# A change to a kernel

A Trainium2 kernel in raw Bass. Each change is traced through the code before it is run; then its result is given, and at the end why.

## The inputs

From the reference program:

~~~python
D_MODEL = 1024
BATCH = 1
SEQ = 256
DEPTH = 1
DEC_BATCH = 1
DEC_SEQ = 64
PAST_LEN = 128
CHUNK = 64
GLA_HEADS = 4
GLA_DK = D_MODEL // 2 // GLA_HEADS
GLA_DV = D_MODEL // GLA_HEADS
GLA_RANK = 16
GLA_GATE_NORM = 16.0
GLA_NORM_EPS = 1e-5
RWKV_HEAD = 64
RWKV_DIM = D_MODEL
RWKV_HEADS = RWKV_DIM // RWKV_HEAD
RWKV_W_RANK = 64
RWKV_A_RANK = 64
RWKV_G_RANK = 128
RWKV_GN_EPS = 64e-5
SSM_INNER = 2 * D_MODEL
SSM_HEADDIM = 64
SSM_HEADS = SSM_INNER // SSM_HEADDIM
SSM_GROUPS = 4
SSM_STATE = 128
SSM_CONV = 4
SSM_CONV_DIM = SSM_INNER + 2 * SSM_GROUPS * SSM_STATE
SSM_NORM_EPS = 1e-5
N_EXPERTS = 64
TOP_K = 8
N_EXPERT_GROUPS = 8
TOPK_GROUPS = 4
D_EXPERT = D_MODEL // 4
D_SHARED = D_EXPERT
ROUTED_SCALE = 2.5
MOE_BLOCK = 256
DN_ALPHA = (2.0 * DEPTH) ** 0.25
DN_BETA = (8.0 * DEPTH) ** -0.25
LN_EPS = 1e-5
N_GATE = 3 * D_MODEL
GLA_PROJ = 2 * GLA_HEADS * GLA_DK + 2 * GLA_HEADS * GLA_DV + GLA_RANK
SSM_PROJ = SSM_INNER + SSM_CONV_DIM + SSM_HEADS
~~~

The reference program's inputs, by name, type and shape:

~~~text
x_prompt: float32 [1, 256, 1024]
x_sample: float32 [1, 64, 1024]
state_gla: float32 [1, 1, 4, 128, 256]
state_rwkv: float32 [1, 1, 16, 64, 64]
state_rwkv_shift: float32 [1, 1, 1, 3328]
state_ssm: float32 [1, 1, 32, 64, 128]
state_ssm_conv: float32 [1, 1, 3, 3072]
ln_in_g: float32 [1024]
ln_in_b: float32 [1024]
w_in: float32 [1, 1024, 14640]
gla_wa2: float32 [1, 16, 512]
gla_ba: float32 [1, 512]
gla_norm_g: float32 [1, 256]
gla_wo: float32 [1, 1024, 1024]
rwkv_mu: float32 [1, 3328]
rwkv_w0: float32 [1, 1024]
rwkv_w2: float32 [1, 64, 1024]
rwkv_a0: float32 [1, 1024]
rwkv_a2: float32 [1, 64, 1024]
rwkv_g2: float32 [1, 128, 1024]
rwkv_k_k: float32 [1, 1024]
rwkv_k_a: float32 [1, 1024]
rwkv_r_k: float32 [1, 16, 64]
rwkv_ln_g: float32 [1, 1024]
rwkv_ln_b: float32 [1, 1024]
rwkv_wo: float32 [1, 1024, 1024]
ssm_conv_w: float32 [1, 4, 3072]
ssm_conv_b: float32 [1, 3072]
ssm_dt_bias: float32 [1, 32]
ssm_a_log: float32 [1, 32]
ssm_d: float32 [1, 32]
ssm_norm_g: float32 [1, 2048]
ssm_wo: float32 [1, 2048, 1024]
w_out: float32 [1, 1024, 1024]
ln1_g: float32 [1, 1024]
ln1_b: float32 [1, 1024]
w_router: float32 [1, 1024, 64]
router_bias: float32 [1, 64]
exp_w1: float32 [1, 64, 1024, 256]
exp_w3: float32 [1, 64, 1024, 256]
exp_w2: float32 [1, 64, 256, 1024]
sh_w1: float32 [1, 1024, 256]
sh_w3: float32 [1, 1024, 256]
sh_w2: float32 [1, 256, 1024]
ln2_g: float32 [1, 1024]
ln2_b: float32 [1, 1024]
~~~

## The kernel

This version passes the check below. Parts that the changes do not touch are left out, as marked.

~~~python
import concourse.bass as bass
from concourse import mybir
from contextlib import ExitStack
FP32 = mybir.dt.float32
I32 = mybir.dt.int32
ALU = mybir.AluOpType
ACT = mybir.ActivationFunctionType
AX = mybir.AxisListType
D = 1024
KT = D // 128
NTOK = 320
TT3 = 3
# ... lines 13 to 48 left out
V_BA, V_GNG, V_CW, V_CB, V_SNG, V_DSK, V_DTB, V_ALOG, V_TOK8 = 82, 86, 88, 184, 208, 224, 240, 241, 242
NV = 245
C_ID, C_ONE, C_BLK, C_M2, C_ML, C_E, C_RST, C_LH, C_PM, C_SEL, C_TRI, C_IOTA = (
    0, 128, 256, 384, 512, 576, 640, 1152, 1280, 1296, 1328, 1456)
NC = 1456 + NTOK
DECAY = 0.6065306597126334
GLA_SCALE = 128 ** -0.5
ALPHA = 2.0 ** 0.25
NE, TOPK, NG, DE = 64, 8, 8, 256
CAP = 64
# ... lines 59 to 66 stand in the diff
MERGE_BANKS = ((0, 1, 2, 2), (3, 5, 4, 4))
def hybrid_layer(nc, io):
    ctx = ExitStack()
    with ctx:
        sems = {}
        def sem(name):
            if name not in sems:
                sems[name] = ctx.enter_context(nc.semaphore(name))
            return sems[name]
        ut = nc.dram_tensor("projected", (NT, 128, NCH, CW), FP32, kind="Internal").ap()
        token_rows = nc.dram_tensor("token_rows", (NTOK, D), FP32, kind="Internal").ap()
        slots = nc.dram_tensor("expert_rows", (SLOTS, D), FP32, kind="Internal").ap()
        PS = ctx.enter_context(nc.psum_tensor("PS", [128, 8, 512], FP32))
        def sb(name, *shape):
            return ctx.enter_context(nc.sbuf_tensor(name, [128, *shape], FP32))
        CON = sb("constants", NC)
        VEC = sb("feature_vectors", NV)
        HISTS = sb("history", NT, 2, HIST)
        H0 = sb("h0", TT3, D)
        H0T = sb("h0T", KT, NTOK)
        REGION = sb("region", 53100 - (NC + NV + NT * 6 + TT3 * D + KT * NTOK))
# ... lines 88 to 101 left out
        def shaped(v, *shape):
            names = "abcd"[:len(shape)]
            if len(shape) <= 1:
                return v
            return v.rearrange(f"p ({' '.join(names)}) -> p {' '.join(names)}",
                               **{k: s for k, s in zip(names[1:], shape[1:])})
# ... lines 108 to 111 left out
        def head(ap, h):
            return ap[64 * h:64 * h + 64]
# ... lines 114 to 123 left out
        def banks(b, k, *shape):
            v = PS[:, b:b + k, :].rearrange("p b n -> p (b n)")
            return shaped(v, *shape)
# ... lines 127 to 154 left out
        EARLY = shaped(REGION[:, early_base:early_base + RING * KT * 128], RING, KT, 128)
# ... lines 156 to 189 left out
        slot = [[REGION[:, (2 * r + i) * 6144:(2 * r + i) * 6144 + 6144] for i in range(2)] for r in range(3)]
        W13 = [[v[:, 0:4096] for v in pair] for pair in slot]
        W2 = [[v[:, 4096:6144] for v in pair] for pair in slot]
# ... lines 193 to 199 left out
        OH, XE, Y, ACC = take(2, 3, 128), take(KT, 128), take(2, D), take(3, D)
        PLACE, INFO, SIL, GA = take(3, NE), take(3, 2 * NE), take(256), take(4)
        acc_end = 36864 + 768 + KT * 128 + 2 * D + 3 * D + 3 * NE + 6 * NE + 256
        TKI, BN2, MV2, RS2 = take(2), take(3, 2, 6), take(3, 2), take(3)
        CNT, FLAGW, EPS, ROOT_MEAN = take(1), take(1), take(1), take(1)
        BN1, MV1, RS1 = BN2, MV2, RS2
        assert at[0] <= REGION.shape[1], at[0]
        LN1 = Y
        LN2H = shaped(XE.rearrange("p a b -> p (a b)"), 2, 512)
        at[0] = 36864
        WRT, RB, SCO, CHO, TIE3 = take(KT, NE), take(NE), take(3, NE), take(3, NE), take(3, NE)
        SBI, CTOT = take(3, NE), take(NE)
        TOP, GSC, GM, CNT3 = take(3, NG, 8), take(3, 8), take(3, 8), take(3)
        assert at[0] <= 36864 + 768 + 1024
        HF = HISTS.rearrange("p a b c -> p (a b c)")
        TRK = shaped(HF[:, 0:192], 3, NE)
        HID, HIDT = HF[:, 0:256], shaped(HF[:, 256:512], 2, 128)
        HT = H0T.rearrange("p a b -> p (a b)")
        SHID, LN2 = shaped(HT[:, 0:2 * NTOK], 2, NTOK), shaped(HT[:, 0:2 * D], 2, D)
# ... lines 219 to 254 left out
        SKIP = 4096
# ... lines 256 to 269 left out
        def mixer_loads(q):
            return (NT + RING - 1 - q) // RING + 6
# ... lines 272 to 280 left out
        LNB = shaped(REGION[:, lnb_base:lnb_base + 2 * D], 2, D)
        BN = shaped(REGION[:, mixer_base + 2 * D:mixer_base + 2 * D + 36], 3, 2, 6)
        MV = shaped(REGION[:, mixer_base + 2 * D + 36:mixer_base + 2 * D + 42], 3, 2)
        RS = REGION[:, mixer_base + 2 * D + 42:mixer_base + 2 * D + 45]
# ... lines 285 to 293 left out
        def _(sp):
            x = io['x'].rearrange("t p d -> p t d")
            sp.dma_start(H0[:, 0, :], x[:, 0, :]).then_inc(sem("x_first_or_halves_in"), 16)
            sp.dma_start(H0[:, 1, :], x[:, 1, :]).then_inc(sem("x_rest_or_shared_in"), 16)
            sp.dma_start(H0[0:64, 2, :], x[0:64, 2, :]).then_inc(sem("x_last_or_values_or_router_in"), 16)
            def weights(m, i, first=False):
# ... lines 300 to 302 left out
                sp.dma_start(WR[:, i, :, :], io['w_in'][TILE[n], :, :, :]).then_inc(sem(f"weights_in{i}"), 16)
            for i in range(RING):
                nc.sync.sem_inc(sem(f"weights_in{i}"), FIRST_IN - 16)
                weights(0, i, first=True)
            sp.dma_start(CON[:, 128:], io['consts'][:, 128:]).then_inc(sem("consts_in_or_rows_kept"), 16)
            sp.dma_start(VEC[:, :], io['vecs']).then_inc(sem("vectors_in"), 16)
            sp.dma_start(HISTS[:, :, :, :], io['hist']).then_inc(sem("vectors_in"), 16)
            def paired(p):
                ring, a = pair_weights(p)
                for k in range(2):
# ... lines 313 to 315 left out
                    landed = f"early_in_or_rows_in{a + k}" if ring is EARLY else f"weights_in{a + k}"
                    sp.dma_start(ring[:, a + k, :, :], io['w_in'][TILE[n], :, :, :]).then_inc(sem(landed), 16)
# ... lines 318 to 324 stand in the diff
            sp.dma_start(G2, io['small_w'][:, 2 * D:3 * D]).then_inc(sem("small_w_in"), 16)
            def paired_out(p):
# ... lines 327 to 337 left out
            def first_rows(a, e, landed):
                sp.dma_start(USS[:, 0, a:e], ut[a:e, :, 0, HIST:CW].rearrange("t p w -> p t w")).then_inc(sem(landed), 16)
# ... lines 340 to 369 left out
            def state_out(s):
                sp.wait_ge(sem("rw_state"), NPC + 1 + s)
                sp.dma_start(io['out_rwkv'][s], SS).then_inc(sem("state_out"), 16)
# ... lines 373 to 377 left out
            for s in range(2):
                sp.dma_start(io['out_shift'][s], SHO[:, s]).then_inc(sem("last_rows_out"), 16)
# ... lines 380 to 388 left out
            sp.dma_start(SS, io['st_rwkv']).then_inc(sem("state_in"), 16)
# ... lines 390 to 406 left out
            for s in range(2):
                sp.dma_start(io['out_conv'][s], CVO[:, s]).then_inc(sem("last_rows_out"), 16)
# ... lines 409 to 426 left out
            sp.dma_start(io['out_ssm'][0], SN).then_inc(sem("state_out"), 16)
            sp.wait_ge(sem("state_out"), 48)
            sp.dma_start(SN, io['st_ssm']).then_inc(sem("state_in"), 16)
# ... lines 430 to 432 left out
            sp.dma_start(io['out_ssm'][1], SN).then_inc(sem("state_out"), 16)
            weights((N_GLA - 1) // RING, (N_GLA - 1) % RING)
            sp.wait_ge(sem("phase_over"), ENG * 3)
            sp.dma_start(WA2, io['small_w'][:, 3 * D:3 * D + 512]).then_inc(sem("small_w_in"), 16)
            for i in range(RING):
                sp.wait_ge(sem(f"store_done{i}"), 16 * ((T_GATE - 1 - i) // RING + 2))
            def gla_rows(c):
                landed = gla_in(c)[0]
                sp.wait_ge(sem("rows_free"), max(c - 1, 0) + (NCH + 2))
                sp.dma_start(UAS[c % 2], ut[T_MISC, :, c, HIST:CW]).then_inc(sem(landed), 16)
                sp.wait_ge(sem("gate_silu"), max(c - 1, 0) + NCH)
                sp.dma_start(UGS[c % 2], ut[T_GLA:T_GLA + 24, :, c, HIST:CW].rearrange("t p w -> p t w")).then_inc(sem(landed), 16)
# ... lines 445 to 447 left out
            def gla_out(s):
                sp.wait_ge(sem("gl_state"), (NPC if s == 0 else NCH) + 1)
                sp.dma_start(io['out_gla'][s], SG).then_inc(sem("state_out"), 16)
# ... lines 451 to 457 left out
            def mixer_weights(d, q, done):
                sp.wait_ge(sem("tile_done"), done)
                sp.dma_start(WR[:, q, :, :], io['wo'][d, q, :, :, :]).then_inc(sem(f"weights_in{q}"), 16)
            def load_unit(u, done):
                d, q = unit_feature(u)
                ring, slots_of, _ = unit_weights(u)
                for k, i in enumerate(slots_of):
                    sp.wait_ge(sem("tile_done"), done[k])
                    sp.dma_start(ring[:, i, :, :], io['wo'][d + k, q, :, :, :]).then_inc(sem(unit_in(u, i)[0]), 16)
# ... lines 467 to 469 left out
            sp.dma_start(SG, io['st_gla']).then_inc(sem("state_in"), 16)
            for u in range(2):
                load_unit(u, (NT, NT))
# ... lines 473 to 479 stand in the diff
                sp.wait_ge(sem(f"store_done{i}"), 16 * ((NT + RING - 1 - i) // RING + 1))
            def gates(d, p):
# ... lines 482 to 493 left out
            for u in range(4, UNITS):
                if u == 8:
                    sp.wait_ge(sem("tile_done"), freed(5))
                    sp.dma_start(WOUT, io['w_out']).then_inc(sem("w_out_in"), 16)
# ... lines 498 to 501 left out
                    gates(u, u % 2)
            sp.wait_ge(sem("tile_done"), freed(UNITS - 1))
# ... lines 504 to 530 stand in the diff
            def rows_in(k):
                t = k // 2
                if k < 4:
# ... lines 534 to 538 left out
            sp.wait_ge(sem("rows_out"), SENT + 2)
            for k in range(4):
                if k == 3:
                    sp.wait_ge(sem("pair_done"), SENT + 1)
# ... lines 543 to 549 stand in the diff
                sp.wait_ge(sem("cleared"), 1)
                for a in range(SLOTS // 128):
                    sp.dma_start(slots[a * 128:a * 128 + 128, :], ROWS[0][:, 0, :]).then_inc(sem("slots_zero"), 16)
                sp.wait_ge(sem("slots_zero"), 16 * (SLOTS // 128) * 2)
                with sp.Fori(0, NP) as m:
                    sp.wait_ge(sem("pair_done"), m * (NBLK - 1) + NP)
                    for i in range(2):
                        up_weights(m * 2 + i, 0, i)
                        down_weights(m * 2 + i, 0, i)
                sp.wait_ge(sem("pair_done"), NP * NBLK)
                sp.wait_ge(sem("rows_out"), NP * NBLK + 2)
                for k in range(6):
                    rows_in(k)
            for t in range(2):
                sp.wait_ge(sem("scaled"), t + 1)
                sp.dma_start(io['out_y'][t], ACC[:, t, :]).then_inc(sem("y_out"), 16)
            sp.wait_ge(sem("scaled"), TT3)
            for h in range(2):
                sp.dma_start(io['out_y'][2, 0:64, 512 * h:512 * h + 512], head(ACC, h)[:, 2, 0:512]).then_inc(sem("y_out"), 16)
            sp.wait_ge(sem("y_out"), 16 * (TT3 + 1))
        @block.tensor
        def _(pe):
            mm, turned = nc.tensor.matmul, nc.tensor.transpose
            def project_part(m, i, ks):
                n = m * RING + i
                if ks[0] == 0:
                    pe.wait_ge(sem(f"weights_in{i}"), max((m + 1) * 16, FIRST_IN))
# ... lines 577 to 583 left out
            def project_pair(m, p):
# ... lines 585 to 588 left out
                X, Z, W = (quad_sum(3 * u + x) for x in range(3))
# ... lines 590 to 595 left out
                for i in (a, b):
                    if p < 2:
                        pe.wait_ge(sem(f"early_in_or_rows_in{i}"), m * 16 + 16)
                    else:
                        pe.wait_ge(sem(f"weights_in{i}"), m * 16 + (FIRST_IN + 16))
# ... lines 601 to 635 left out
            pe.wait_ge(sem("consts_in_or_rows_kept"), 16)
# ... lines 637 to 929 left out
            def merge_part(d, q, b):
                pe.wait_ge(sem(f"weights_in{q}"), d * 16 + 16 * ((NT + RING - 1 - q) // RING + 1))
# ... lines 932 to 939 left out
            def merge_unit(u):
                p, q = PAIRS + u, UNIT_ORDER[u % 4]
                ring, (a, b), _ = unit_weights(u)
                X, Z, W = (PS[:, 3 * (u % 2) + x, 0:160] for x in range(3))
# ... lines 944 to 1014 left out
            pe.wait_ge(sem("x_rest_or_shared_in"), 32)
# ... lines 1016 to 1026 left out
            last.then_inc(sem("shared_hid"), 1)
            pe.wait_ge(sem("chosen"), 1)
            for t in range(TT3):
                for u in range(t + 1):
                    last = mm(PS[:, 3, t * NE:t * NE + NE], TRI if u == t else ONE, CHO[:, u, :], start=(u == 0), stop=(u == t))
# ... lines 1032 to 1048 stand in the diff
                if h == 0:
                    pe.wait_ge(sem("onehot"), n + 1)
                    pe.wait_ge(sem("x_left"), n + 1)
                for k in range(4):
                    for t in range(2):
                        last = mm(bank(h, 4, 128)[:, k], H0[:, t, (4 * h + k) * 128:(4 * h + k) * 128 + 128], OH[:, p, t, :],
# ... lines 1055 to 1061 left out
                else:
# ... lines 1063 to 1065 left out
                    else:
                        for i in range(2):
                            for t in range(TT3):
                                last = mm(PS[tiles(i), 4, 0:2], OH[:, p, t, tiles(i)], INFO[:, t, 4 * m + 2 * i:4 * m + 2 * i + 2],
                                          start=(t == 0), stop=(t == TT3 - 1))
                    if not sent:
                        for i in range(2):
                            for t in range(TT3):
                                w = 128 if t < 2 else 64
# ... lines 1075 to 1090 stand in the diff
                    last = turned(PS[:, 3, f * 128:f * 128 + 128], HID[:, f * 128:f * 128 + 128], ID)
                last.then_inc(sem("hid_turned"), 1)
            def down(n, r, loads):
                pe.wait_ge(sem("hidt_ready"), n + 1)
                pe.wait_ge(sem(DOWN_IN[r]), loads * 32 + DOWN_BASE[r])
                pe.wait_ge(sem("y_left"), n + 1)
                pe.wait_ge(sem("y_right"), n + 1)
# ... lines 1098 to 1122 left out
            def fetched_half(n, h):
                if h == 0:
                    pe.wait_ge(sem("x_left"), n + 1)
                    pe.wait_ge(sem("fetched"), 16 * (FETCHED.index(n) + 1))
                rows = XR[FETCHED.index(n) % 2]
# ... lines 1128 to 1130 left out
            def rows_half(n, h):
                if n in FETCHED:
                    fetched_half(n, h)
# ... lines 1134 to 1151 stand in the diff
            for t in range(2):
                combine(t, 0)
            turn(n)
            down(n, n % 3, n // 3 + 1)
            combine(2, 0)
            pe.wait_ge(sem("y_right"), NP + 1)
            combine(0, 1, (1,))
            pe.wait_ge(sem("y_left"), NP + 1)
# ... lines 1160 to 1172 left out
            for k in range(4):
                for h in range(2):
                    last = mm(head(PS, h)[:, back[2][h], :], E, ROWS[4][:, k, h * 512:h * 512 + 512], start=False, stop=(k == 3))
            last.then_inc(sem("tokens"), 1)
            more = overflowed(pe)
            with pe.If(more > 0):
                pe.wait_ge(sem("added"), 4)
                with pe.Fori(0, NP) as m:
                    for b in range(NBLK - 1):
# ... lines 1182 to 1188 stand in the diff
                for t in range(TT3):
                    last = add_kept(t, True, True)
                last.then_inc(sem("tokens"), 1)
        @block.scalar
        def _(act):
            def a_(out, in_, f, **kw):
                return nc.scalar.activation(out, in_, f, **kw)
            act.dma_start(ID, io['consts'][:, C_ID:C_ID + 128]).then_inc(sem("ident_in"), 16)
            act.dma_start(GBR, io['lnv'][0:2, :].rearrange("r (k f) -> (r k) f", f=128)).then_inc(sem("ident_in"), 16)
# ... lines 1198 to 1203 left out
            for t in range(TT3):
# ... lines 1205 to 1212 left out
                if t == 0:
                    nc.scalar.sem_inc(sem("tile_moved"), 2)
            act.wait_ge(sem("vectors_in"), 32)
            for i in range(RING):
                nc.scalar.sem_inc(sem(f"store_done{i}"), 16)
# ... lines 1218 to 1261 left out
            for p in range(PAIRS):
                X, Z, W = (quad_sum(3 * (p % 2) + x) for x in range(3))
# ... lines 1264 to 1348 left out
            nc.scalar.sem_inc(sem("ss_bcs"), 1)
# ... lines 1350 to 1438 left out
            for u in range(UNITS):
                X, Z, W = (PS[:, 3 * (u % 2) + x, 0:160] for x in range(3))
# ... lines 1441 to 1471 left out
            act.wait_ge(sem("shared_hid"), 1)
            a_(SHID, PS[:, 4:6, 0:NTOK], ACT.Silu)
            act.drain().then_inc(sem("shared_silu"), 1)
            nc.scalar.sem_inc(sem("x_left"), 1)
            def x_step(n):
                act.wait_ge(sem("x_half"), n + 1)
# ... lines 1478 to 1484 stand in the diff
                act.wait_ge(sem("hid_turned"), n + 1)
                a_(HIDT, bank(3, 2, 128, n=256), ACT.Copy)
                act.drain().then_inc(sem("hidt_ready"), 1)
            def y_step(n, p):
                act.wait_ge(sem("pair_done"), n + 1)
                act.wait_ge(sem("rows_out"), n + 1)
                g = n % 4 if isinstance(n, int) else p
                a_(Y[:, p, 512:D], PS[:, 6, :], ACT.Copy, scale=GA[:, g:g + 1])
                act.drain().then_inc(sem("y_right"), 1)
                if isinstance(n, int) and n >= NP - 2:
                    a_(Y[:, p, 0:512], PS[:, 5, :], ACT.Copy, scale=GA[:, g:g + 1])
# ... lines 1496 to 1504 stand in the diff
            for n in range(NP):
                steady(n, n % 2, n + 1 < NP)
            with act.If(more > 0):
                with act.Fori(0, NP) as m:
                    for b in range(NBLK - 1):
                        n = m * (NBLK - 1) + (NP + b)
                        x_step(n)
# ... lines 1512 to 1517 left out
            first, spare = PS[:, 0:2, :], shaped(Y[:, 0, :], 2, 512)
            a_(spare, first, ACT.Copy, scale=1.0 / D, accum_out=MV2[:, 0, 0:1])
            act.drain()
            a_(ROOT_MEAN, MV2[:, 0, 0:1], ACT.Copy, scale=1.0 / 32)
            act.drain()
# ... lines 1523 to 1529 stand in the diff
            for t in (1, 2):
                act.wait_ge(sem("ln_var"), 2 * TT3 + t)
                rstd(t)
        @block.vector
        def _(dve):
            def tt(out, a, b, op):
                return dve.tensor_tensor(out, a, b, op)
            def ts(out, a, s1, s2, op0, op1=None):
                return dve.tensor_scalar(out, a, s1, s2, op0, op1) if op1 is not None else \
                    dve.tensor_scalar(out, a, s1, s2, op0)
            def stt(out, a, s, b, op0, op1):
                return dve.scalar_tensor_tensor(out=out, in0=a, scalar=s, in1=b, op0=op0, op1=op1)
            mul, add, sub, mx = ALU.mult, ALU.add, ALU.subtract, ALU.max
            def layer_norm(X, t, g, b, n_ln, BN=BN, MV=MV, RS=RS, w=128, eps=1e-5):
                X, BN, MV, RS, g, b = X[0:w], BN[0:w], MV[0:w], RS[0:w], g[0:w], b[0:w]
# ... lines 1545 to 1585 left out
            dve.wait_ge(sem("x_rest_or_shared_in"), 16)
# ... lines 1587 to 1604 left out
            nc.vector.sem_inc(sem("token_sums"), 1)
# ... lines 1606 to 1608 left out
            nc.vector.sem_inc(sem("quads_out"), 2)
# ... lines 1610 to 1617 left out
            def quads(p):
                u, a, b = p % 2, 2 * (p % 2), 2 * (p % 2) + 1
                X, Z, W = (quad_sum(3 * u + x) for x in range(3))
# ... lines 1621 to 1645 left out
            nc.vector.sem_inc(sem("rw_state"), 1)
            dve.wait_ge(sem("consts_in_or_rows_kept"), 16)
            b = [bank(k, 8, L) for k in range(6)]
            rows = lambda c, k: USS[:, c % 2, 8 * k:8 * k + 8]
            def convolve(n):
# ... lines 1651 to 1660 left out
                nc.vector.sem_inc(sem(f"store_done{i}"), 16)
# ... lines 1662 to 1834 left out
            nc.vector.sem_inc(sem("ss_z_free"), 1)
# ... lines 1836 to 1859 left out
            def ssm(c):
# ... lines 1861 to 1896 left out
                nc.vector.sem_inc(sem("ss_z_free"), 1)
# ... lines 1898 to 1923 left out
            nc.vector.sem_inc(sem("rows_free"), 1)
            nc.vector.sem_inc(sem("gl_out"), 1)
            def gla(c):
# ... lines 1927 to 1950 left out
                nc.vector.sem_inc(sem("rows_free"), 1)
# ... lines 1952 to 2016 left out
            def unit_out(u):
                p, (d, q) = PAIRS + u, unit_feature(u)
                X, Z, W = (PS[:, 3 * (u % 2) + x, 0:160] for x in range(3))
# ... lines 2020 to 2042 left out
                if q == UNIT_ORDER[3]:
                    nc.vector.sem_inc(sem("merged"), 2)
            for u in range(UNITS):
# ... lines 2046 to 2052 stand in the diff
                dve.wait_ge(sem("w_out_done"), TT3 - t)
                if t == 2:
                    for h in range(2):
                        stt(H0[0:64, 2, 512 * h:512 * h + 512], head(H0, h)[:, 2, 512 * h:512 * h + 512], ALPHA,
                            head(PS, h)[:, 6 + h, :], mul, add)
                else:
                    stt(H0[:, t, :], H0[:, t, :], ALPHA, banks(2 * t, 2, D), mul, add)
# ... lines 2060 to 2064 left out
                nc.vector.sem_inc(sem("h_ready"), 1)
            def wide(ap, n):
                return ap.to_broadcast([128, TT3, n])
# ... lines 2068 to 2099 left out
            for t in range(TT3):
                s3 = SBI[:, t].rearrange("p (g k) -> p g k", k=8)
                tt(s3, s3, GM[:, t].unsqueeze(2).to_broadcast([128, NG, 8]), add)
            dve.drain()
            for t in range(TT3):
                dve.max(TOP[:, t, 0, :], SBI[:, t])
            dve.drain()
            choose(CHO, SBI, TOP[:, :, 0, 7:8], TOPK, TIE3, TRK, NE)
# ... lines 2108 to 2144 stand in the diff
                    for i in range(2):
# ... lines 2146 to 2172 stand in the diff
                        e = 2 * FETCHED[k] + i
                        ts(OHF[:, t, 64 * i:64 * i + 64], CON[:, C_IOTA:C_IOTA + CAP], PLACE[:, t, e:e + 1], None, ALU.is_equal)
                dve.drain().then_inc(sem("score_room_or_fetch_onehot"), 1)
            def fetch_index(k):
                dve.wait_ge(sem("affine_turned_or_fetch_info"), k + 2)
                dve.tensor_copy(GAF[:, k:k + 1], PS[:, 4, 4:5])
                ts(IDXF[:, k:k + 1], PS[:, 4, 5:6], float(SKIP), None, add)
                ts(TOKF[:, k:k + 1], PS[:, 4, 6:7], 0.125, float(SKIP), mul, add)
                dve.drain().then_inc(sem("zeroed_or_fetch_index"), 1)
            def x_step(n, p, sent=True, more=False):
                dve.wait_ge(sem("x_done"), n + 1)
                if more:
                    dve.wait_ge(sem("rows_out"), n + 1)
                elif n > 3:
                    dve.wait_ge(sem("rows_out"), n - 1)
                g = p if more else n % 4
                dve.tensor_copy(XE[:, 4:8], bank(1, 4, 128))
                if not more and n in FETCHED:
                    k = FETCHED.index(n)
                    dve.tensor_copy(GA[:, g:g + 1], GAF[:, k:k + 1])
                    dve.drain().then_inc(sem("x_right"), 1)
                    return
                if more:
                    for i in range(2):
                        q = slice(64 * i, 64 * i + 64)
                        dve.tensor_copy(GA[q, p:p + 1], PS[q, 4, 2 * i:2 * i + 1])
                        ts(IDX[q, p:p + 1], PS[q, 4, 2 * i + 1:2 * i + 2], float(SKIP), None, add)
                    dve.drain().then_inc(sem("x_right"), 1)
                    return
                dve.tensor_copy(GA[:, g:g + 1], PS[:, 4, 0:1])
                if sent:
                    ts(IDX[:, g:g + 1], PS[:, 4, 1:2], float(SKIP), None, add)
                else:
                    ts(TKI[:, p:p + 1], PS[:, 4, 2:3], 0.125, None, mul)
                dve.drain().then_inc(sem("x_right"), 1)
# ... lines 2208 to 2211 left out
            def y_step(n, p):
                dve.wait_ge(sem("pair_done"), n + 1)
                g = p
                if isinstance(n, int):
                    dve.wait_ge(sem("rows_out"), n + 1)
                    g = n % 4
                ts(Y[:, p, 0:512], PS[:, 5, :], GA[:, g:g + 1], None, mul)
                dve.drain().then_inc(sem("y_left"), 1)
# ... lines 2220 to 2247 left out
            more = overflowed(dve)
            x_step(0, 0)
            for n in range(NP):
# ... lines 2251 to 2256 stand in the diff
                    nc.vector.sem_inc(sem("onehot"), 1)
                elif n + 2 < NP:
                    onehot(n + 2, n % 2, 0)
                if 0 < n <= len(FETCHED):
                    fetch_index(n - 1)
                if n < len(FETCHED):
# ... lines 2263 to 2282 left out
            with dve.If(more > 0):
# ... lines 2284 to 2289 left out
                with dve.Fori(0, NP) as m:
                    for b in range(NBLK - 1):
                        n = m * (NBLK - 1) + (NP + b)
                        onehot(m, b % 2, b + 1)
                        x_step(n, b % 2, True, True)
                        hid_step(n)
                        y_step(n, b % 2)
                for k in range(6):
                    dve.wait_ge(sem(f"early_in_or_rows_in{k}"), rows_landed(k) + 16 if k < 4 else 16)
# ... lines 2299 to 2305 stand in the diff
                g, b = (LN2[:, k:k + 1, :].rearrange("p o (a b) -> p (o a) b", b=512) if t < 2 else LN2H[:, k:k + 1, :]
                        for k in range(2))
# ... lines 2308 to 2330 left out
        def _(pool):
            ptt, mul, add, sub = pool.tensor_tensor, ALU.mult, ALU.add, ALU.subtract
            flat = lambda x: x.rearrange("p a b -> p (a b)")
            def weight_sums(p):
# ... lines 2335 to 2339 left out
                for i in (a, b):
                    if ring is EARLY:
                        pool.wait_ge(sem(f"early_in_or_rows_in{i}"), p // 4 * 16 + 16)
                    else:
                        pool.wait_ge(sem(f"weights_in{i}"), p // 4 * 16 + FIRST_IN + 16)
# ... lines 2345 to 2353 left out
            def keep_rows(t, k):
                w = 128 if t < 2 else 64
                ptt(H0[0:w, t, :], H0[0:w, t, :], LNB[0:w, k, :], add if k else mul)
                pool.drain()
            kept_rows = [(t, k) for k in range(2) for t in range(TT3)]
            for p in range(PAIRS):
# ... lines 2360 to 2366 stand in the diff
            nc.gpsimd.sem_inc(sem("rows_free"), 1)
            def front_squares(c):
# ... lines 2369 to 2439 left out
            nc.gpsimd.sem_inc(sem("token_sums"), 1)
            for q, done in ((2, NT + 5), (3, NT + 7), (1, NT + 8)):
# ... lines 2442 to 2447 left out
                nc.gpsimd.sem_inc(sem("token_sums"), 1)
            last_slot = pool.to_reg(SLOTS - 1)
            def scatter(m, p, n):
                pool.wait_ge(sem("y_left"), n + 2)
                pool.wait_ge(sem("y_right"), n + 2)
                nc.gpsimd.sem_inc(sem("rows_taken"), 1)
                fetched = isinstance(n, int) and n in FETCHED
# ... lines 2455 to 2460 left out
                nc.gpsimd.sem_inc(sem("rows_out"), 1)
            pool.wait_ge(sem("slots_zero"), 16 * (SLOTS // 128))
            def fetch_rows(k):
                pool.wait_ge(sem("zeroed_or_fetch_index"), k + 2)
                if k > 0:
                    pool.wait_ge(sem("fetched"), 16 * k)
                if k > 1:
                    pool.wait_ge(sem("x_done"), FETCHED[k - 2] + 1)
                pool.indirect_dma_start(XR[k % 2], None, token_rows[:, :], bass.IndirectOffsetOnAxis(ap=TOKF[:, k:k + 1], axis=0),
                                        bounds_check=NTOK - 1, oob_is_err=False).then_inc(sem("fetched"), 16)
            pool.wait_ge(sem("consts_in_or_rows_kept"), 16 + 16 * TT3)
# ... lines 2472 to 2475 left out
            more = overflowed(pool)
            with pool.If(more > 0):
                pool.wait_ge(sem("tokens"), TT3)
                nc.gpsimd.sem_inc(sem("rows_out"), 2)
# ... lines 2480 to 2585 left out
def kernel(**inputs):
# ... lines 2587 to 2592 left out
    io = {k: nc.dram_tensor(k, v.shape, _mybir.dt.from_np(v.dtype), kind="ExternalInput").ap() for k, v in a.items()}
    for n, s in _OUTS:
        io['out_' + n] = nc.dram_tensor('out_' + n, s, _mybir.dt.float32, kind="ExternalOutput").ap()
# ... lines 2596 to 2608 left out
~~~

## The check

Each version is built for the chip and then run in the instruction-level simulator with its race detector on. The run must end, and the outputs must be finite and agree with the reference within bounds. A version can fail by a data race, a semaphore race, a deadlock, NaN or inf, wrong values, a read of memory that it has not written, or a refusal by the build. The simulator fills memory that was never written with NaN and refuses most reads of bytes that still belong to an earlier tile. The race detector takes semaphore waits and drains, with what follows from them, as order. Queue order serves between TensorE's matmuls and transposes, except in the row-tile case below; on another engine it does not order a compute instruction's write after an earlier compute instruction's read, whatever the distance. It also counts as data races, when nothing orders them, two engines on one PSUM bank and 32-partition quadrant, reads included; two matmuls from different row tiles of one tiling mode into one bank and quadrant; and two Pool instructions in which different Q7 cores both read or both write the same 16 partitions, the cores being counted from each operand's start partition. A wait on an engine's compute instruction covers its earlier compute instructions. Most reads of SBUF or PSUM bytes last written under another tensor's name are refused, padding included.

## Change 1, to the kernel above

~~~diff
--- before.py
+++ after.py
@@ -59,8 +59,8 @@
 NP = NE // 2
 SENT = NP - 2
 NBLK = NTOK // CAP
-FETCHED = (4, 5, 6, 7, 8, 12, 18, 24)
-FETCH_RUNS = ((0, 5), (5, 8))
+FETCHED = (4, 5, 6, 7, 8, 9, 12, 18, 24)
+FETCH_RUNS = ((0, 6), (6, 9))
 SLOTS = NTOK * TOPK
 MIX_ORDER = (0, 2, 3, 1)
 STEP_ORDER = (0, 2, 1, 3)
@@ -318,7 +318,7 @@
             for p in range(2):
                 paired(p)
             for k in range(2):
-                sp.dma_start(LNB[:, k, :], io['lnv'][k:k + 1, :].to_broadcast([128, D])).then_inc(sem("ln_in"), 16)
+                sp.dma_start(LNB[:, k, :], io['lnv'][k:k + 1, :].to_broadcast([128, D])).then_inc(sem("ln_or_shared_in"), 16)
             for k in range(2):
                 sp.dma_start(LORA[64 * k:64 * k + 64], io['small_w'][64 * k:64 * k + 64, k * D:k * D + D]
                              ).then_inc(sem("small_w_in"), 16)
@@ -473,7 +473,7 @@
             for k, q in enumerate(MIX_ORDER[:3]):
                 mixer_weights(1, q, NT + 1 + k)
             for k in range(2):
-                sp.dma_start(LN1[:, k, :], io['lnv'][2 + k:3 + k, :].to_broadcast([128, D])).then_inc(sem("ln_in"), 16)
+                sp.dma_start(LN1[:, k, :], io['lnv'][2 + k:3 + k, :].to_broadcast([128, D])).then_inc(sem("ln_or_shared_in"), 16)
             gla_out(1)
             sp.wait_ge(sem("phase_over"), ENG * 4)
             for i in range(RING):
@@ -504,27 +504,35 @@
             sp.dma_start(WRT, io['w_router']).then_inc(sem("x_last_or_values_or_router_in"), 16)
             sp.dma_start(RB, io['router_bias'].to_broadcast([128, NE])).then_inc(sem("x_last_or_values_or_router_in"), 16)
             sp.wait_ge(sem("merged"), 8)
-            sp.dma_start(slot[1][1], io['moe_w'][NE, :, :]).then_inc(sem("x_rest_or_shared_in"), 16)
+            sp.dma_start(W13[1][1], io['moe_w'][NE, :, 0:4096]).then_inc(sem("x_rest_or_shared_in"), 16)
             def up_weights(e, r, i):
                 sp.dma_start(W13[r][i], io['moe_w'][e, :, 0:4096]).then_inc(sem(f"weights_in{r}"), 16)
             def down_weights(e, r, i):
                 sp.dma_start(W2[r][i], io['moe_w'][e, :, 4096:6144]).then_inc(sem(DOWN_IN[r]), 16)
-            for e in (0, 1, 2, 4, 5, 3):
+            def up_half(e, r, i, h):
+                sp.dma_start(W13[r][i][:, 2048 * h:2048 * h + 2048],
+                             io['moe_w'][e, :, 2048 * h:2048 * h + 2048]).then_inc(sem(f"weights_in{r}"), 16)
+            for e in (0, 1, 2, 4, 5):
                 if e == 4:
                     sp.wait_ge(sem("w_out_done"), TT3)
-                if e == 3:
+                if e == 5:
                     sp.wait_ge(sem("h_ready"), 2 * TT3)
-                    for t in range(TT3):
-                        w = 128 if t < 2 else 64
-                        sp.dma_start(token_rows[t * 128:t * 128 + w, :], H0[0:w, t, :]).then_inc(sem("consts_in_or_rows_kept"), 16)
-                    sp.wait_ge(sem("shared_used"), 1)
+                    sp.dma_start(Y.rearrange("p a b -> p (a b)"), io['moe_w'][NE, :, 4096:6144]
+                                 ).then_inc(sem("ln_or_shared_in"), 16)
                 up_weights(e, e // 2, e % 2)
                 down_weights(e, e // 2, e % 2)
+            for t in range(TT3):
+                w = 128 if t < 2 else 64
+                sp.dma_start(token_rows[t * 128:t * 128 + w, :], H0[0:w, t, :]).then_inc(sem("consts_in_or_rows_kept"), 16)
+            down_weights(3, 1, 1)
+            sp.wait_ge(sem("shared_hid"), 1)
+            up_weights(3, 1, 1)
             more = overflowed(sp)
             for n in range(3, NP):
-                sp.wait_ge(sem("hid_done"), n - 2)
-                for i in range(2):
-                    up_weights(2 * n + i, n % 3, i)
+                for h in range(2):
+                    sp.wait_ge(sem("hid_halves"), 2 * n - 5 + h)
+                    for i in range(2):
+                        up_half(2 * n + i, n % 3, i, h)
                 sp.wait_ge(sem("pair_done"), n - 2)
                 for i in range(2):
                     down_weights(2 * n + i, n % 3, i)
@@ -543,7 +551,7 @@
                 rows_in(k)
             sp.wait_ge(sem("x_done"), FETCHED[-1] + 1)
             for k in range(2):
-                sp.dma_start(LN2[:, k, :], io['lnv'][4 + k:5 + k, :].to_broadcast([128, D])).then_inc(sem("ln_in"), 16)
+                sp.dma_start(LN2[:, k, :], io['lnv'][4 + k:5 + k, :].to_broadcast([128, D])).then_inc(sem("ln_or_shared_in"), 16)
             rows = slots[2048:SLOTS, :].rearrange("(p k) d -> p k d", k=4)
             sp.dma_start(ROWS[4], rows).then_inc(sem("x_first_or_halves_in"), 16)
             with sp.If(more > 0):
@@ -1032,17 +1040,17 @@
             for u in range(TT3):
                 last = mm(PS[:, 3, 192:192 + NE], ONE, CHO[:, u, :], start=(u == 0), stop=(u == TT3 - 1))
             last.then_inc(sem("places"), 1)
-            pe.wait_ge(sem("shared_act"), 1)
-            w2 = shaped(W2[1][1], 2, D)
-            for t in range(TT3):
+            def shared_rows(t):
                 pe.wait_ge(sem("shared_free"), t + 1)
                 for f in range(2):
                     for h in range(2):
                         out = PS[:, 4 + 2 * t + h, :] if t < 2 else head(PS, h)[:, 4 + h, :]
                         last = mm(out, SHID[:, f, t * 128:t * 128 + (128 if t < 2 else 64)],
-                                  w2[:, f, h * 512:h * 512 + 512], start=(f == 0), stop=(f == 1))
+                                  Y[:, f, h * 512:h * 512 + 512], start=(f == 0), stop=(f == 1))
                 last.then_inc(sem("shared_out"), 1)
-            pe.drain().then_inc(sem("shared_used"), 1)
+            pe.wait_ge(sem("shared_act"), 1)
+            pe.wait_ge(sem("ln_or_shared_in"), 80)
+            shared_rows(0)
             def tiles(i):
                 return slice(64 * i, 64 * i + 64)
             def gather(n, m, p, h, sent=True, more=False):
@@ -1075,16 +1083,17 @@
                                 last = mm(PS[tiles(i), 4, 2:3], OH[0:w, p, t, tiles(i)], VEC[0:w, V_TOK8 + t:V_TOK8 + t + 1],
                                           start=(t == 0), stop=(t == TT3 - 1))
                     last.then_inc(sem("x_done"), 1)
-            def hidden(n, r, loads):
+            def hidden(n, r, landed):
                 pe.wait_ge(sem("x_left"), n + 2)
-                pe.wait_ge(sem(f"weights_in{r}"), loads * 32 + 16 * mixer_loads(r))
+                pe.wait_ge(sem(f"weights_in{r}"), landed * 32 + 16 * mixer_loads(r))
                 for k in range(KT):
                     if k == KT // 2:
                         pe.wait_ge(sem("x_right"), n + 1)
                     for i in range(2):
                         last = mm(PS[tiles(i), 2, :], XE[:, k, tiles(i)], W13[r][i][:, k * 512:k * 512 + 512],
                                   start=(k == 0), stop=(k == KT - 1))
-                last.then_inc(sem("hid_done"), 1)
+                    if k % (KT // 2) == KT // 2 - 1:
+                        last.then_inc(sem("hid_halves"), 1)
             def turn(n):
                 pe.wait_ge(sem("hid_ready"), n + (5 * NCH + 1))
                 for f in range(2):
@@ -1134,18 +1143,23 @@
                 else:
                     gather(n, n, n % 2, h, n < SENT)
             gather(0, 0, 0, 0)
-            pe.wait_ge(sem("shared_free"), TT3 + 2)
+            pe.wait_ge(sem("shared_free"), 3)
             gather(0, 0, 0, 1)
             for n in range(NP - 1):
+                hidden(n, n % 3, n // 3 * 2 + 1)
+                if n == 0:
+                    for t in (1, 2):
+                        shared_rows(t)
                 if 0 < n <= len(FETCHED):
                     fetched_info(n - 1)
-                hidden(n, n % 3, n // 3 + 1)
                 rows_half(n + 1, 0)
                 turn(n)
+                if n == 0:
+                    pe.wait_ge(sem("shared_free"), TT3 + 2)
                 rows_half(n + 1, 1)
                 down(n, n % 3, n // 3 + 1)
             n = NP - 1
-            hidden(n, n % 3, n // 3 + 1)
+            hidden(n, n % 3, n // 3 * 2 + 1)
             pe.wait_ge(sem("turned_back"), 2)
             pe.wait_ge(sem("y_left"), NP)
             pe.wait_ge(sem("y_right"), NP)
@@ -1182,7 +1196,7 @@
                         n = m * (NBLK - 1) + (NP + b)
                         for h in range(2):
                             gather(n, m, b % 2, h, True, True)
-                        hidden(n, 0, m + 12)
+                        hidden(n, 0, m + 22)
                         turn(n)
                         down(n, 0, m + 12)
                 pe.wait_ge(sem("added"), 5)
@@ -1478,7 +1492,7 @@
                 a_(XE[:, 0:4], bank(0, 4, 128), ACT.Copy)
                 act.drain().then_inc(sem("x_left"), 1)
             def silu_step(n):
-                act.wait_ge(sem("hid_done"), n + 1)
+                act.wait_ge(sem("hid_halves"), n * 2 + 2)
                 a_(SIL, PS[:, 2, 0:256], ACT.Silu)
                 act.drain().then_inc(sem("silu_ready"), 1)
             def turn_step(n):
@@ -1496,9 +1510,12 @@
                     act.drain().then_inc(sem("y_left"), 1)
             def steady(n, p, more=True):
                 silu_step(n)
-                if more:
+                fetched = isinstance(n, int) and n + 1 in FETCHED
+                if more and not fetched:
                     x_step(n + 1)
                 turn_step(n)
+                if fetched:
+                    x_step(n + 1)
                 y_step(n, p)
             more = overflowed(act)
             x_step(0)
@@ -1523,7 +1540,7 @@
             a_(spare, first, ACT.Square, scale=-1.0 / 32, bias=ROOT_MEAN, accum_out=MV2[:, 0, 1:2])
             act.drain()
             rstd(0)
-            act.wait_ge(sem("ln_in"), 96)
+            act.wait_ge(sem("ln_or_shared_in"), 112)
             for h in range(2):
                 a_(head(LN2H, h), head(LN2, h)[:, :, 512 * h:512 * h + 512], ACT.Copy)
             act.drain().then_inc(sem("ln_rstd"), 1)
@@ -2046,7 +2063,7 @@
                 unit_out(u)
                 if u + 2 < UNITS:
                     unit_sums(u + 2)
-            dve.wait_ge(sem("ln_in"), 64)
+            dve.wait_ge(sem("ln_or_shared_in"), 64)
             dve.memset(SCO, 0.0)
             dve.drain().then_inc(sem("score_room_or_fetch_onehot"), 1)
             def h1(t):
@@ -2108,37 +2125,19 @@
             dve.memset(CHO[64:128, 2], 0.0)
             dve.drain().then_inc(sem("chosen"), 1)
             tt(TIE3, SCO, CHO, mul)
-            for t in range(TT3):
-                dve.tensor_tensor_scan(TRK[:, t], CHO[:, t], CON[:, C_ONE:C_ONE + NE], 0.0, add, mul)
-            dve.drain()
-            dve.tensor_reduce(CNT3, TIE3, AX.X, add)
-            stt(INFO[:, :, 1:2 * NE:2], TRK, -1.0 - SKIP, wide(VEC[:, V_TOK8:V_TOK8 + TT3].unsqueeze(2), NE), add, add)
-            ts(CNT, VEC[:, V_TOK8 + 2:V_TOK8 + 3], -0.5, 1024.0, mul, add)
-            dve.drain()
-            ts(TRK[:, 2], TRK[:, 2], 4.5, 252.0, ALU.is_gt, mul)
-            dve.drain()
-            stt(INFO[:, 2, 1:2 * NE:2], TRK[:, 2], CNT, INFO[:, 2, 1:2 * NE:2], add, add)
-            ts(CNT3, CNT3, 1e-30, None, mx)
+            ts(SBI[:, 0:2], CHO[:, 0:2], -1e4, 1e4, mul, add)
+            for g in range(2):
+                ts(head(SBI, g)[:, 2], CHO[0:64, 2], -1e4, 1e4, mul, add)
             dve.wait_ge(sem("shared_silu"), 1)
             tt(SHID, SHID, PS[:, 6:8, 0:NTOK], mul)
             dve.drain().then_inc(sem("shared_act"), 1)
             nc.vector.sem_inc(sem("shared_free"), 2)
-            dve.reciprocal(CNT3, CNT3)
-            dve.drain()
-            stt(INFO[:, :, 0:2 * NE:2], TIE3, 2.5, wide(CNT3.unsqueeze(2), NE), mul, mul)
-            dve.drain()
-            dve.memset(INFO[64:128, 2], 0.0)
-            dve.drain()
-            ts(TIE3[:, 0:2], CHO[:, 0:2], -1e4, 1e4, mul, add)
-            for g in range(2):
-                ts(head(TIE3, g)[:, 2], CHO[0:64, 2], -1e4, 1e4, mul, add)
             dve.wait_ge(sem("places"), 1)
             ts(PLACE[:, 0:2], bank(3, 8, NE)[:, 0:2], 1.0, None, mul)
             for g in range(2):
                 ts(head(PLACE, g)[:, 2], PS[0:64, 3, 128:192], 1.0, None, mul)
-            dve.tensor_copy(CTOT, PS[:, 3, 192:192 + NE])
             dve.drain()
-            tt(PLACE, PLACE, TIE3, add)
+            tt(PLACE, PLACE, SBI, add)
             dve.drain()
             def onehot(m, p, b):
                 for t in range(TT3):
@@ -2146,27 +2145,39 @@
                         ts(OH[:, p, t, 64 * i:64 * i + 64], CON[:, C_IOTA + CAP * b:C_IOTA + CAP * b + CAP],
                            PLACE[:, t, bass.ds(m * 2 + i, 1)], None, ALU.is_equal)
                 dve.drain().then_inc(sem("onehot"), 1)
+            onehot(0, 0, 0)
+            for t in range(TT3):
+                dve.tensor_tensor_scan(TRK[:, t], CHO[:, t], CON[:, C_ONE:C_ONE + NE], 0.0, add, mul)
+            dve.tensor_copy(CTOT, PS[:, 3, 192:192 + NE])
+            dve.drain()
+            dve.tensor_reduce(CNT3, TIE3, AX.X, add)
+            stt(INFO[:, :, 1:2 * NE:2], TRK, -1.0 - SKIP, wide(VEC[:, V_TOK8:V_TOK8 + TT3].unsqueeze(2), NE), add, add)
+            ts(CNT, VEC[:, V_TOK8 + 2:V_TOK8 + 3], -0.5, 1024.0, mul, add)
+            dve.drain()
+            ts(TRK[:, 2], TRK[:, 2], 4.5, 252.0, ALU.is_gt, mul)
+            ts(CNT3, CNT3, 1e-30, None, mx)
+            dve.drain()
+            stt(INFO[:, 2, 1:2 * NE:2], TRK[:, 2], CNT, INFO[:, 2, 1:2 * NE:2], add, add)
+            dve.reciprocal(CNT3, CNT3)
+            dve.drain()
+            stt(INFO[:, :, 0:2 * NE:2], TIE3, 2.5, wide(CNT3.unsqueeze(2), NE), mul, mul)
             dve.tensor_reduce(CNT, CTOT, AX.X, mx)
             dve.drain()
+            dve.memset(INFO[64:128, 2], 0.0)
             ts(CNT, CNT, float(CAP), None, ALU.is_gt)
             dve.drain()
             dve.tensor_copy(FLAG[:, :], CNT)
             dve.drain().then_inc(sem("flag"), 1)
-            onehot(0, 0, 0)
-            for t in range(2):
+            def shared_sums(t):
                 dve.wait_ge(sem("shared_out"), t + 1)
-                stt(ACC[:, t, :], H0[:, t, :], ALPHA, banks(4 + 2 * t, 2, D), mul, add)
-                dve.drain()
-                nc.vector.sem_inc(sem("shared_free"), 1)
-            dve.wait_ge(sem("shared_out"), TT3)
-            for h in range(2):
-                stt(head(ACC, h)[:, 2, 0:512], head(H0, h)[:, 2, 512 * h:512 * h + 512], ALPHA,
-                    head(PS, h)[:, 4 + h, :], mul, add)
-            dve.drain()
-            nc.vector.sem_inc(sem("shared_free"), 1)
-            nc.vector.sem_inc(sem("y_left"), 1)
-            nc.vector.sem_inc(sem("y_right"), 1)
-            nc.vector.sem_inc(sem("rows_out"), 2)
+                if t < 2:
+                    stt(ACC[:, t, :], H0[:, t, :], ALPHA, banks(4 + 2 * t, 2, D), mul, add)
+                else:
+                    for h in range(2):
+                        stt(head(ACC, h)[:, 2, 0:512], head(H0, h)[:, 2, 512 * h:512 * h + 512], ALPHA,
+                            head(PS, h)[:, 4 + h, :], mul, add)
+                dve.drain().then_inc(sem("shared_free"), 1)
+            shared_sums(0)
             def fetch_onehot(k):
                 for t in range(TT3):
                     for i in range(2):
@@ -2251,6 +2262,12 @@
                 if n == NP - 1:
                     fold_rows(0, 1)
                 hid_step(n)
+                if n == 0:
+                    for t in (1, 2):
+                        shared_sums(t)
+                    nc.vector.sem_inc(sem("y_left"), 1)
+                    nc.vector.sem_inc(sem("y_right"), 1)
+                    nc.vector.sem_inc(sem("rows_out"), 2)
                 if n + 1 < NP:
                     x_step(n + 1, (n + 1) % 2, n + 1 < SENT)
                 if n + 2 in FETCHED:
@@ -2299,7 +2316,7 @@
                     sum_rows(dve, k)
                 dve.drain().then_inc(sem("added"), 1)
                 dve.wait_ge(sem("tokens"), TT3 + 1)
-            dve.wait_ge(sem("ln_in"), 96)
+            dve.wait_ge(sem("ln_or_shared_in"), 112)
             for t in range(TT3):
                 dve.wait_ge(sem("tokens"), t + 1)
                 x, y = total(t), in_halves(ACC[:, t, :], t)
@@ -2360,7 +2377,7 @@
                 weight_sums(p)
                 if p == 1:
                     pool.wait_ge(sem("h0T_ready"), EVICTED)
-                    pool.wait_ge(sem("ln_in"), 32)
+                    pool.wait_ge(sem("ln_or_shared_in"), 32)
                 if 0 < p <= len(kept_rows):
                     keep_rows(*kept_rows[p - 1])
             meet(pool, 1)
~~~

### Trace

1. Hunks in order.
 - FETCHED gains 9; FETCH_RUNS becomes (0,6),(6,9).
 - `ln_in` becomes `ln_or_shared_in`, with one more DMA; last waits 112.
 - SP loads only `W13[1][1]` for the shared expert; its down weights go to `Y`. Expert 3 loads split: down after the `h_ready` wait, up after `shared_hid`. `up_half` halves columns, on `hid_halves`.
 - PE: `shared_rows(t)`, t=0 before the gathers, t=1,2 after `hidden(0)`; banks 4,5 / 6,7 / 4,5. `hidden` counts `landed` and increments twice; `fetched_info` moves behind it; overflow uses m+22.
 - ACT: silu waits n*2+2; `x_step` follows `turn_step` for fetched pairs.
 - DVE: mask in `SBI` instead of `TIE3`; `onehot(0)` ahead of the INFO work; `shared_sums` split; the y and rows_out increments move into n=0.

2. FETCH_RUNS. The old list is 4..8 in steps of 1, then 12,18,24 in steps of 6. The new runs are 4..9 and 12,18,24, both even steps, so the pair is consistent. `fetch_rows(5)` waits `x_done` FETCHED[3]+1=8, for XR[1] last read by pair 7; `fetch_rows(8)` waits 13 for XR[0], read by pair 12. DVE runs `fetch_index(8)` at n=9. The widths of GAF, IDXF and TOKF and the Pool loop are left out.

3. `ln_or_shared_in`: LNB gives 32, LN1 64, Y 80, LN2 112. Can a wait be met by a later load? Y is issued after `h_ready` 6, which DVE raises only after its wait for 64. PE's 80 precedes the gathers, while LN2 is issued after `x_done` 25. Each threshold includes every load issued by then.

4. Y's bytes. LN1 = Y. The wait `h_ready, 2 * TT3` also guards copying the finished H0 to token_rows, and LN1 serves only to finish H0, so its reads precede the DMA. Overwriting Y: `y_step(0)` waits `pair_done` 1, and `down(0)` stands behind `shared_rows(1)` and `(2)` on PE. Layout: 2048 columns flat into [2, D], as W2 was. Y's bytes are written under REGION's name, the one under which `Y` is read.

5. Slot [1][1]. `up_weights(3,1,1)` waits `shared_hid`, set on the last shared up-projection matmul. `down_weights(3,1,1)` fills 4096:6144, which no shared load uses now. SP's waits up to there (w_out_done, h_ready, shared_hid) need nothing SP issues later, and Y, which PE's wait for 80 needs, comes before `overflowed(sp)`.

6. Weight counts. Pairs 0..2 give 32 each; later pairs four halves, 64. Pair 3: (1*2+1)*32=96=32+64. Pair 30: 21*32=32+10*64. Overflow trip m: 21+m+1=m+22. Halves: pair 3 waits 1 and 2; `hidden(0)` increments after k=3 (columns 0:2048) and k=7. Pair 6 waits 7 and 8, which are pair 3's halves, so no later load can fill an earlier pair's count. Pair 31 waits 57 and 58, pair 28's. Silu waits 2n+2, all of `hidden(n)`. PE matmuls complete in program order, as the Trainium skill's TensorE page states, so each increment covers its half.

7. The early `onehot(0, 0, 0)`. Offsets from 36864: OH 0:768, XE 768:1792. Overlaid: WRT 0:512, RB 512:576, SCO 576:768, CHO 768:960, TIE3 960:1152, SBI 1152:1344, CTOT 1344:1408, CNT3 up to 1651. OH[:,0] is 0:384, over WRT only, whose router use preceded the scores. But PE may now gather while DVE still reads CHO, TIE3, CTOT and CNT3, and ACT's `a_(XE[:, 0:4], ...)` lands on 768:1280. Does anything hold ACT? Its code has `more = overflowed(act)` before `x_step(0)`; that value comes from FLAG, whose `flag` increment follows every one of those reads and their drains. The body of `overflowed` is left out, but the flag can only be read after that increment. DVE's own half of XE comes after its waits and drains. The overlap is ordered.

8. INFO. Before the first `gather(0,...,1)`, which multiplies by INFO, PE waits `shared_free` 3, raised by `shared_sums(0)` after all INFO work. `shared_rows(0)` needs only `shared_free` 1 (2 are given after SHID), so no cycle arises.

9. DVE chain. TRK scan, drain, INFO odd columns; TRK[:,2] is rewritten after a drain; CNT3 reduce, drain, max, drain, reciprocal, drain, use. CNT: written, drain, read in INFO[2], drain, overwritten by the CTOT reduce, drain, compare, drain, copy. The memset of INFO[64:128,2] follows a drain after the INFO writes. SBI's mask is written after the `chosen` drain, and read after the SHID drain and the PLACE drain. Every dependent pair has a drain.

10. PSUM banks. Bank 3: CTOT is read later, but PE's next write there is `turn(0)`, which waits for `hid_ready` from DVE's `hid_step(0)`. Bank 4: gather(0) h=1 writes it after `shared_free` 3; DVE `x_step(0)` reads it and raises `x_right` 1; `hidden(0)` waits that at k=4, then `shared_rows(2)` overwrites banks 4 and 5. Banks 6,7 are free since `shared_free` 2. Before `rows_half(1,1)` writes bank 4, PE waits 5 = 2+3 sums. `down(0)` into 5 and 6 waits `y_left` and `y_right` 1, raised after the last sums.

11. Cycle at n=0? PE: hidden(0), shared_rows(1,2), rows_half(1,0), turn(0). DVE: hid_step(0), sums 1 and 2, then `x_step(1)`. ACT needs `rows_out` 1 in `y_step(0)`, from DVE before `x_step(1)`. No circle. `rows_out` from Pool follows `y_right` 2, which ACT raises after seeing DVE's 2: increments ordered.

12. `fetched_info(n-1)` after `hidden(n)`: its bank 4 write now follows `x_right` n+1, so DVE's reads are done. DVE reads columns 4:7 in `fetch_index(n-1)`; PE's next `fetched_info(n)` needs `fetch_onehot(n)`, issued behind it, and the bank 4 write of `rows_half(n+2,1)` follows `turn(n+1)`, hence `hid_step(n+1)`. ACT's swap: `turn(n)` needs neither `x_step(n+1)` nor its `x_left`; on PE `hidden(n+1)` is the first that does. XE is written after `x_half`, behind `hidden(n)`.

13. SHID in HT: LN2 or XR could overlay it, but fetch_rows(0) follows `fetch_index(0)` at DVE n=1, after `shared_out` 3.

14. Weighing. No printed line shows a fault. The riskiest new access is ACT's XE write over CHO and TIE3, closed by `more = overflowed(act)` standing before `x_step(0)`. Remaining doubt lies in unseen lines: the fetch buffers' widths, Pool's fetch order, other users of Y. The forecast is a pass.

Verdict before the run: it passes the check (chance of passing: 77 in 100).

### Result

The version passed the check. It also gave the right result on a Trainium2 chip.

## Why change 1 passed

A near version failed with a semaphore race:

~~~text
SemaphoreRace: SP (I-609) increments semaphore 101:x_rest_or_shared_in from 32 to 48 and is not ordered after PE (I-6521)'s wait for it >= 32, which can be met by SP (I-598) (incremented it to 32) and also by this update: on hardware the wait may pass after either.
~~~

From that version to this one (the hunks that bear on the fault; 5 others are left out):

~~~diff
--- before.py
+++ after.py
@@ -519,5 +519,5 @@
                     sp.wait_ge(sem("h_ready"), 2 * TT3)
                     sp.dma_start(Y.rearrange("p a b -> p (a b)"), io['moe_w'][NE, :, 4096:6144]
-                                 ).then_inc(sem("x_rest_or_shared_in"), 16)
+                                 ).then_inc(sem("ln_or_shared_in"), 16)
                 up_weights(e, e // 2, e % 2)
                 down_weights(e, e // 2, e % 2)
@@ -552,5 +552,5 @@
             sp.wait_ge(sem("x_done"), FETCHED[-1] + 1)
             for k in range(2):
-                sp.dma_start(LN2[:, k, :], io['lnv'][4 + k:5 + k, :].to_broadcast([128, D])).then_inc(sem("ln_in"), 16)
+                sp.dma_start(LN2[:, k, :], io['lnv'][4 + k:5 + k, :].to_broadcast([128, D])).then_inc(sem("ln_or_shared_in"), 16)
             rows = slots[2048:SLOTS, :].rearrange("(p k) d -> p k d", k=4)
             sp.dma_start(ROWS[4], rows).then_inc(sem("x_first_or_halves_in"), 16)
@@ -1050,5 +1050,5 @@
                 last.then_inc(sem("shared_out"), 1)
             pe.wait_ge(sem("shared_act"), 1)
-            pe.wait_ge(sem("x_rest_or_shared_in"), 48)
+            pe.wait_ge(sem("ln_or_shared_in"), 80)
             shared_rows(0)
             def tiles(i):
@@ -2064,5 +2064,5 @@
                 if u + 2 < UNITS:
                     unit_sums(u + 2)
-            dve.wait_ge(sem("ln_in"), 64)
+            dve.wait_ge(sem("ln_or_shared_in"), 64)
             dve.memset(SCO, 0.0)
             dve.drain().then_inc(sem("score_room_or_fetch_onehot"), 1)
~~~

It could most easily have broken at the completion count for the shared down weights loaded into `Y`. SP issues that load after `sp.wait_ge(sem("h_ready"), 2 * TT3)`.

The near version counted it on `x_rest_or_shared_in`, where PE waits for 32. The message names SP's increment from 32 to 48 as able to meet that wait and not ordered after it. SP waited for `h_ready`, which the checker did not accept as following PE's wait.

This version counts the load on `ln_or_shared_in`. Four earlier loads make 64, and `dve.wait_ge(sem("ln_or_shared_in"), 64)` stands on DVE before `h1` and the printed `h_ready` increment. So the increment to 80 follows the wait for 64. Other `h_ready` increments are in lines left out. PE then waits for 80. The two `LN2` loads come after SP has waited for `x_done` 25, a count that PE reaches only behind its wait for 80, so they cannot meet the 80 early.

The deciding rule behind the message: an increment that a wait did not count, but by which the wait can also be met, must be ordered after the wait or after the increments that the wait counted. The DMA page supports it: two DMAs in flight on one semaphore can fill each other's counts.

The trace in hindsight. The forecast was right. Step 3 decided it: "Can a wait be met by a later load?" is the near version's fault, and its 32, 64, 80 and 112 recount correctly (2, 4, 5 and 7 loads of 16). Step 14 ranked the `XE` overlay as riskier; the near run failed at the semaphore instead. Steps 2, 3, 4, 7, 12 and 13 rest partly on left-out lines: the widths of the fetch buffers, the other `h_ready` increments, the last uses of `LN1`, the body of `overflowed`, the body of `fetched_info` and the place of `XR`. The pass settles the doubts about these for the checker, and the right result on the chip agrees for that run.

To carry over. When a change adds a DMA to a semaphore already in use, check for every earlier wait on it that something orders the new increment after that wait or after the increments that it counts, not merely that the totals add up.
